# A change to a kernel

A Trainium2 kernel in raw Bass. Each change is traced through the code before it is run; then its result is given, and at the end why.

## The inputs

From the reference program:

~~~python
D_MODEL = 1024
BATCH = 1
SEQ = 512
DEPTH = 1
CHUNK = 64
N_LEFT_CHUNKS = 8
BAND = (N_LEFT_CHUNKS + 1) * CHUNK
D_MIX = D_MODEL
D_ATTN = D_MIX // 2
HEAD_DIM = 64
N_HEADS = D_ATTN // HEAD_DIM
D_POOL = D_MIX - D_ATTN
POOL_WINDOWS = (2, 4, 8, 16)
N_POOL_GROUPS = len(POOL_WINDOWS)
POOL_GROUP_DIM = D_POOL // N_POOL_GROUPS
REL_CLIP = 128
N_REL = 2 * REL_CLIP + 1
D_FF = 2816
D_IN = 3 * D_ATTN + D_POOL
EPS = 1e-6
NEG_INF = -1e30
N_DIFF_HEADS = 4
DIFF_HEAD_DIM = 64
DIFF_V_DIM = 2 * DIFF_HEAD_DIM
DIFF_WIDTH = N_DIFF_HEADS * DIFF_V_DIM
N_MLSTM_HEADS = 4
MLSTM_QK_DIM = 64
MLSTM_V_DIM = 128
MLSTM_WIDTH = N_MLSTM_HEADS * MLSTM_V_DIM
MIX_WIDTH = DIFF_WIDTH + MLSTM_WIDTH
CONV_WIDTH = 4
Q_BLOCK = 128
D_FF_2 = 4 * D_MODEL
ROPE_THETA = 10000.0
IN_WIDTH = sum(IN_SIZES)
IN_OFFSETS = tuple(int(o) for o in np.cumsum(IN_SIZES)[:-1])
CONV_CH = 2 * N_MLSTM_HEADS * MLSTM_QK_DIM
_drawn_inputs = setup_inputs
def setup_inputs(seed=0):
    out = dict(first_inputs(seed))
    for name, value in second_inputs(seed + 1).items():
        if name != "x":
            out[name + "_2"] = value
    return out
def setup_inputs(seed=0):
    import zlib
    import numpy as np
    out = dict(_drawn_inputs(seed))
    spreads = {}
    factors = {'q_norm': 4.405, 'k_norm': 4.821, 'conv_b_2': 8.0, 'b_igate_2': 8.0, 'lambda_k2_2': 6.17}
    for name, (base, spread) in spreads.items():
        noise = np.random.default_rng([zlib.crc32(name.encode()), seed]).standard_normal(out[name].shape)
        drawn = base * np.exp(spread * noise) if base else spread * noise
        out[name] = __import__('jax').numpy.asarray(drawn.astype(out[name].dtype))
    for name, factor in factors.items():
        out[name] = (out[name] * factor).astype(out[name].dtype)
    return out
~~~

## The kernel

This version passes the check below. Parts that the changes do not touch are left out, as marked.

~~~python
from contextlib import ExitStack
import numpy as np
import concourse.bass as bass
from concourse import mybir
ALU = mybir.AluOpType
ACT = mybir.ActivationFunctionType
F32 = mybir.dt.float32
F32R = mybir.dt.float32r
P = 128
S = 512
TT = S // P
D = 1024
DT = D // P
# ... lines 14 to 17 left out
HALF = 16
HEADS = 8
DH = 4
MH = 4
# ... lines 22 to 24 left out
RING = 4
BANKS = 4
AHEAD = 2
C_IDENT, C_FLIP, C_SWAP, C_HSUM, C_ONES, C_MASKT, C_CAUSAL = (128 * i for i in range(7))
# ... lines 29 to 58 left out
def numbered(sizes):
    first, n = {}, 0
    for name, size in sizes:
        first[name] = n
        n += size
    return first, n
FT = FF // P
FT2 = FF2 // P
BLK, NBLK = numbered([
# ... lines 68 to 72 left out
RES, NRES = numbered([
# ... lines 74 to 81 left out
GEN, _ = numbered([("f1", 8), ("m1", 8), ("f2", 8), ("m2", 8), ("f3", 8)])
SQ, _ = numbered([("f1", 8), ("m1", 8), ("f2", 8), ("m2", 16), ("post1", 8), ("f3", 8), ("post2", 8)])
SPREAD, _ = numbered([("f1", 1), ("m1", 1), ("f2", 1), ("m2", 2), ("post1", 1), ("f3", 1), ("post2", 1)])
# ... lines 85 to 87 left out
def build(nc, t):
    with ExitStack() as ctx:
# ... lines 90 to 154 left out
        with ExitStack() as s:
            max_rows = sb("max_rows", [36, S], F32R, s)
            sum_rows = sb("sum_rows", [36, S], F32R, s)
            rstd_rows = sb("rstd_rows", [36, S], F32R, s)
# ... lines 159 to 192 left out
        def turned_unit(h, q, low):
            first, step = (q + 1, 5) if h % 2 == 0 else (15 - 5 * q, 6)
            return turned[:, low, first:first + step * q + 1:step, :]
        def turned_keys(h, k, low):
            first = 6 * k + 1 if h % 2 == 0 else 5 * (3 - k)
            return turned[:, low, first:first + TT - k, :].rearrange("p b n -> p (b n)")
        bank = [ctx.enter_context(nc.psum_tensor(f"bank{i}", [P, S], F32)) for i in range(8)]
        landed = [sem(f"landed{r}") for r in range(RING)]
# ... lines 201 to 205 left out
        x_new, xt_hi, xt_lo = sem("x_new"), sem("xt_hi"), sem("xt_lo")
# ... lines 207 to 219 left out
        CI = lambda c, n=P, rows=P: const[0:rows, c:c + n]
        def split3(pe, out, a_hi, a_lo, b_hi, b_lo, start, stop, new_block=False):
            mm = pe.matmul(out, a_hi, b_hi, start=start, stop=False)
            if new_block:
                mm.then_inc(w_used, 1)
            pe.matmul(out, a_hi, b_lo, start=False, stop=False)
            return pe.matmul(out, a_lo, b_hi, start=False, stop=stop)
        def free_bank(pe, r, it=None, step=0):
            n = r - BANKS + 1
            if it is not None:
                pe.wait_ge(acc_free, it * step + n)
            elif n > 0:
                pe.wait_ge(acc_free, n)
        def block_ready(pe, b, it=None, step=0):
            pe.wait_ge(w_lo, b + 1 if it is None else it * step + (b + 1))
# ... lines 235 to 240 left out
        def w_tiles(b, width=P):
            hi, lo = w_high[b % RING], w_low[b % RING]
            return (hi[:].rearrange("p (k n) -> p k n", n=width), lo[:].rearrange("p (k n) -> p k n", n=width))
        def fetch(sp, b, src, it=None, step=0, width=P):
            if it is not None:
                sp.wait_ge(w_used, it * step + (b - RING + 1))
            elif b >= RING:
                sp.wait_ge(w_used, b - RING + 1)
            dst = w_raw[b % RING][:].rearrange("p (k n) -> p k n", n=width)
            nk = src.shape[1]
            sp.dma_start(dst[:, 0:nk, :], src).then_inc(landed[b % RING], 16)
        def sp_up(sp, name, mats, ht0, tiles):
            per = RING // len(mats)
            def turn(it):
                q = 0
                for j in range(per):
                    for m in mats:
                        b = BLK[name] + q
                        if it is None:
                            src = w_dram[m][:, :, (ht0 + j) * P:(ht0 + j + 1) * P]
                        else:
                            src = w_dram[m][:, :, bass.ds(it * (per * P) + (ht0 + j) * P, P)]
                        fetch(sp, b, src, it, RING)
                        q += 1
            first = 1 if BLK[name] < RING else 0
# ... lines 266 to 286 left out
        rel_pad_dram = nc.dram_tensor("rel_padded_rows", [HEADS, 384], F32).ap()
# ... lines 288 to 292 left out
        m_rturned, m_rows_hi, m_rows_lo = sem("m_rstd_turned"), sem("m_rows_hi"), sem("m_rows_lo")
# ... lines 294 to 312 left out
        m_bc, m_score, m_diag, m_exp, m_prod, m_phi, m_plo, m_pv, m_egr, m_nsq, m_ncp, m_dn, m_dsq, m_sqs, m_stat, m_std, m_rec, m_bcr, m_norm, m_hi, m_lo = (
# ... lines 314 to 319 left out
        def _(sp):
# ... lines 321 to 338 left out
            sp.wait_ge(w_used, b - RING + 1)
            gw = w_raw[b % RING][:].rearrange("p (k n) -> p k n", n=P)
            with nc.allow_non_contiguous_dma("eight columns of w_in_2"):
                sp.dma_start(gw[:, :, 0:MH], w_dram["w_in_2"][:, :, 3072:3076]).then_inc(landed[b % RING], 16)
# ... lines 343 to 360 left out
        def _(act):
            def load(dst, src):
                SMALL.append(1)
                with nc.allow_non_contiguous_dma("small vectors, once"):
                    act.dma_start(dst, src).then_inc(small_in, 16)
# ... lines 366 to 388 left out
            def split_hi(b, it=None, step=0):
                if it is None:
                    if b >= NBLK:
                        return
                    act.wait_ge(landed[b % RING], 16 * (b // RING + 1))
                    if b >= RING:
                        act.wait_ge(w_used, b - RING + 1)
                    if b == BLK["gate"]:
                        act.wait_ge(gate_in, 16)
                else:
                    act.wait_ge(landed[b % RING], it * (16 * step // RING) + 16 * (b // RING + 1))
                    act.wait_ge(w_used, it * step + (b - RING + 1))
                for piece in block_parts(b, it):
                    last = act.copy(piece(w_high[b % RING]), piece(w_raw[b % RING]))
                last.then_inc(w_hi, 1)
            def residual(sqk, n, g, dst):
                act.activation(dst[:, n, :], x[:, n, :], ACT.Identity, scale=gains[:, g, n:n + 1]).then_inc(xt_hi, 1)
                if sqk is not None:
                    square(sqk + n, x[:, n, :])
            def square(i, src, scale=1.0):
                if i >= 2:
                    act.wait_ge(sq_added, i - 1)
                act.activation(sq[:, i % 2, :], src, ACT.Square, scale=scale).then_inc(sq_ready, 1)
# ... lines 412 to 417 left out
            def up(name, dst, gated, head=None):
                per = 2 if gated else 4
                tiles = FT - HALF if (gated and name.endswith("1")) else HALF
                def turn(it):
                    for j in range(per):
                        c = HID[name] + j
                        val = lambda n: n if it is None else it * per + n
                        def nxt(q):
                            b = BLK[name] + q + AHEAD
# ... lines 427 to 439 stand in the diff
                            act.activation(ff_t[:, j % 2, :], ff_z[:, j % 2, :], ACT.Square).then_inc(t_ready, 1)
                            act.wait_ge(t_ready, val(c + 1))
                        act.copy(dst[:, bass.ds(idx, 1), :] if it is not None else dst[:, idx, :],
                                 ff_t[:, j % 2, :]).then_inc(hid_hi, 1)
                if head is not None:
                    head()
                    turn(None)
                with act.Fori(0 if head is None else 1, tiles // per) as it:
                    turn(it)
            def down(name, blocks, each=None):
                for n in range(DT):
                    for q in range(blocks):
                        split_hi(BLK[name] + n * blocks + q + AHEAD)
                    if each is not None:
# ... lines 454 to 462 left out
            for b in range(AHEAD):
                split_hi(b)
            act.wait_ge(gain_in, 16)
# ... lines 466 to 471 stand in the diff
                up(f"f{f}_up0", hid, True, head(f"f{f}"))
                down(f"f{f}_dn0", 2)
                up(f"f{f}_up1", hid, True)
                def each(n):
                    act.wait_ge(acc_free, RES[f"f{f}_dn1"] + n + 1)
                    if f == 1:
                        residual(SQ["m1"], n, 1, part[0])
                    else:
                        square(SQ["m2"] + 2 * n, y_tmp[:, n % 2, :])
                        act.wait_ge(x_new, n + 1)
                        residual(None, n, 4, part[0])
# ... lines 483 to 491 stand in the diff
                if i >= 2:
                    act.wait_ge(h_stat, i - 1)
                act.activation(head_sq[:, i % 2, :], qk_raw[:, i, :], ACT.Square).then_inc(y_sq, 1)
            for i in range(3):
                split_hi(BLK["v"] + i + AHEAD)
# ... lines 497 to 501 left out
            split_hi(BLK["v"] + 3 + AHEAD)
# ... lines 503 to 505 left out
            for i in range(TT):
                act.wait_ge(acc_ready, RES["v"] + i + 1)
                act.activation(part[2][:, i, :], bank[(RES["v"] + i) % BANKS][:], ACT.Identity,
                               scale=r_col[:, i:i + 1]).then_inc(ev_hi, 1)
            def toeplitz(h):
                if h >= 2:
                    act.wait_ge(b_mm, h - 1)
                src = rel_pad_dram[h:h + 1, 1:2].copy()
                src = bass.AP(src.tensor, src.offset, [[1, P], [128, 2], [1, P]])
                act.dma_start(toep[:, h % 2, :, :], src).then_inc(toep_in[h % 2], 16)
# ... lines 516 to 538 left out
            for u in range(4 * HEADS + 8):
                if u < 4 * HEADS and u % 8 == 4:
                    split_hi(BLK["u"] + u // 8 + AHEAD)
# ... lines 542 to 552 left out
            split_hi(BLK["poolw"] + AHEAD)
            for g in range(4):
                act.wait_ge(acc_ready, RES["poolw"] + g + 1)
                act.activation(part[1][:, 4 + g, :], bank[(RES["poolw"] + g) % BANKS][:], ACT.Identity,
                               scale=pool_gain[:, g:g + 1]).then_inc(ev_hi, 1)
            for n in range(DT):
# ... lines 559 to 564 stand in the diff
                act.copy(part[1][:, i, :], rope_c[:, i % 2, :]).then_inc(r_hi, 1)
            act.wait_ge(x_new, DT)
# ... lines 567 to 573 left out
            split_hi(BLK["gate"] + AHEAD)
# ... lines 575 to 580 left out
            for i in range(8):
                split_hi(BLK["dqk"] + i + AHEAD)
# ... lines 583 to 586 left out
            for i in range(4):
                split_hi(BLK["dv"] + i + AHEAD)
            for i in range(TT):
                act.wait_ge(acc_ready, RES["dv"] + i + 1)
                act.activation(part[2][:, i, :], bank[(RES["dv"] + i) % BANKS][:], ACT.Identity,
# ... lines 592 to 604 left out
            for w in range(4 * DH + 8):
                if w < 4 * DH:
                    if w % 2 == 0:
                        split_hi(BLK["mqk"] + w // 2 + AHEAD)
# ... lines 609 to 616 left out
            for i in range(2):
                split_hi(BLK["mv"] + i + AHEAD)
# ... lines 619 to 622 left out
            act.copy(rstd_rows[0:DH, :], bank[6][0:DH, :]).then_inc(e_rows_hi, 1)
# ... lines 624 to 629 left out
            for i in range(2, 4):
                split_hi(BLK["mv"] + i + AHEAD)
# ... lines 632 to 634 left out
            for i in range(TT):
                act.wait_ge(acc_ready, RES["mv"] + i + 1)
                act.activation(part[2][:, i, :], bank[(RES["mv"] + i) % BANKS][:], ACT.Identity,
# ... lines 638 to 653 left out
            def m_head(h):
                act.wait_ge(m_bc, 2 * h + 2)
                if h >= 1:
                    act.wait_ge(m_dn, h)
                act.activation(m_eg, bank[3][:], ACT.Exp).then_inc(m_egr, 1)
                act.wait_ge(m_pv, TT * (h + 1))
                if h >= 1:
                    act.wait_ge(m_stat, h)
                act.activation(m_sq, bank[h % 2][:], ACT.Square, scale=float(P) ** -0.5).then_inc(m_nsq, 1)
            def m_den_square(h):
# ... lines 664 to 683 stand in the diff
            act.wait_ge(x_spilled, 16)
            act.dma_start(x[:], x_spill[0]).then_inc(x_returned, 16)
            for n in range(DT):
                if n > 0:
# ... lines 688 to 693 stand in the diff
                residual(SQ["f3"], n, 6, part[1])
            act.dma_start(x_spill[1], x[:]).then_inc(x_spilled, 16)
            up("f3_up0", part[0], False, head("f3"))
            down("f3_dn0", 2)
            up("f3_up1", part[0], False)
            def last(n):
                if n == 0:
# ... lines 701 to 707 left out
            for n in range(DT):
                act.wait_ge(acc_ready, RES["final"] + n + 1)
                act.copy(out_tok[:, :, n * P:(n + 1) * P],
                         bank[(RES["final"] + n) % BANKS][:].rearrange("p (t d) -> p t d", t=TT)).then_inc(y_final, 1)
        @block.vector
        def _(dve):
# ... lines 714 to 718 left out
            def split_lo(b, it=None, step=0):
                if it is None:
                    if b >= NBLK:
                        return
                    dve.wait_ge(w_hi, b + 1)
                else:
                    dve.wait_ge(w_hi, it * step + (b + 1))
                for piece in block_parts(b, it):
                    last = dve.tensor_tensor(piece(w_low[b % RING]), piece(w_raw[b % RING]), piece(w_high[b % RING]).bitcast(F32),
                                             ALU.subtract)
                last.then_inc(w_lo, 1)
            def result(r):
                dve.wait_ge(acc_ready, r + 1)
                return bank[r % BANKS]
            def residual_lo(gen, n, g, dst):
                dve.wait_ge(xt_hi, GEN[gen] + n + 1)
                dve.scalar_tensor_tensor(dst[:, 8 + n, :], x[:, n, :], gains[:, g, n:n + 1], dst[:, n, :].bitcast(F32),
                                         ALU.mult, ALU.subtract).then_inc(xt_lo, 1)
            def norm_spread(col, n_diag):
                if n_diag > 0:
                    dve.wait_ge(bc_ready, n_diag)
                for i in range(TT):
                    last = dve.tensor_scalar(diag[:, i, :], CI(C_IDENT), r_col[:, col + i:col + i + 1], None, ALU.mult)
                last.then_inc(diag_ready, 1)
            def norm(name):
                dve.wait_ge(std_ready, SPREAD[name] + 1)
                link(dve.reciprocal(r_col[:, 0:TT], std_col[:, 0:TT]))
                norm_spread(0, SPREAD[name])
                dve.wait_ge(rstd_ready, SPREAD[name] + 1)
            def up(name, dst, gated, head=None):
                per = 2 if gated else 4
                tiles = FT - HALF if (gated and name.endswith("1")) else HALF
                def turn(it):
                    for j in range(per):
                        c = HID[name] + j
                        val = lambda n: n if it is None else it * per + n
                        rval = lambda n: n if it is None else it * BANKS + n
                        def nxt(q):
                            b = BLK[name] + q + AHEAD
                            split_lo(b) if it is None else split_lo(b, it, RING)
                        idx = j if it is None else it * per + j
                        place = dst[:, idx, :] if it is None else dst[:, bass.ds(idx, 1), :]
                        if gated:
# ... lines 762 to 768 stand in the diff
                            dve.wait_ge(s_ready, val(c + 1))
                            dve.tensor_tensor(ff_t[:, j % 2, :], ff_s[:, j % 2, :], ff_u[:, j % 2, :], ALU.mult).then_inc(t_ready, 1)
# ... lines 771 to 777 stand in the diff
                        dve.wait_ge(hid_hi, val(c + 1))
                        dve.tensor_tensor(low_of(dst, place, idx, it), ff_t[:, j % 2, :], place.bitcast(F32), ALU.subtract).then_inc(hid_done, 1)
                low_of = lambda d, place, idx, it: part[2][:, idx, :] if it is None else part[2][:, bass.ds(idx, 1), :]
                if head is not None:
                    head()
                    turn(None)
                with dve.Fori(0 if head is None else 1, tiles // per) as it:
                    turn(it)
            def down(name, blocks, each):
                for n in range(DT):
                    r = RES[name] + n
                    b = BLK[name] + n * blocks + AHEAD
                    if blocks == 2:
                        split_lo(b)
                    acc = result(r)
                    each(n, acc)
                    split_lo(b + blocks - 1)
# ... lines 795 to 801 left out
            for n in range(DT):
# ... lines 803 to 805 left out
                    residual_lo("f1", n - 1, 0, part[0])
# ... lines 807 to 812 stand in the diff
                                         lam_in[0:64, 2 * i + 1:2 * i + 2], ALU.mult)
# ... lines 814 to 820 left out
            def ffn(f, hid):
# ... lines 822 to 824 left out
                def one(n, acc):
                    add_half(n, acc)
                    residual_lo("m1", n, 1, part[0])
                def two(n, acc):
                    dve.scalar_tensor_tensor(y_tmp[:, n % 2, :], acc[:], 0.5, x[:, n, :], ALU.mult, ALU.add).then_inc(acc_free, 1)
                    dve.wait_ge(acc_free, RES["f2_dn1"] + n + 1)
                    dve.tensor_scalar(x[:, n, :], y_tmp[:, n % 2, :], gains[:, 3, n:n + 1], None, ALU.mult).then_inc(x_new, 1)
# ... lines 832 to 837 stand in the diff
                dve.memset(u_pad[:, g, 0:PAD], 0.0)
            dve.memset(win[:, 0, 0:PAD], 0.0)
            dve.memset(win[:, 1, 0:PAD], 0.0).then_inc(pads_zero, 1)
# ... lines 841 to 847 stand in the diff
                    dve.wait_ge(ev_hi, seen + i + 1)
                    dve.scalar_tensor_tensor(part[2][:, 4 + i, :], acc[:], r_col[:, col + i:col + i + 1],
                                             part[2][:, i, :].bitcast(F32), ALU.mult, ALU.subtract).then_inc(acc_free, 1)
            for i in range(3):
                split_lo(BLK["v"] + i + AHEAD)
# ... lines 853 to 861 left out
            for i in range(8):
# ... lines 863 to 867 left out
                if i == 0:
                    split_lo(BLK["v"] + 3 + AHEAD)
# ... lines 870 to 910 left out
            for u in range(4 * HEADS + 8):
# ... lines 912 to 921 left out
                if u < 4 * HEADS and u % 8 == 4:
                    split_lo(BLK["u"] + u // 8 + AHEAD)
# ... lines 924 to 931 left out
            split_lo(BLK["poolw"] + AHEAD)
# ... lines 933 to 937 left out
            for n in range(DT):
                acc = result(RES["out1"] + n)
# ... lines 940 to 945 stand in the diff
            link(dve.tensor_tensor(r_col[:, 2 * TT:3 * TT], r_col[:, 0:TT], r_col[:, 0:TT], ALU.mult))
# ... lines 947 to 950 left out
            norm_spread(TT, SPREAD["m2"])
            norm_spread(0, SPREAD["m2"] + 1)
# ... lines 953 to 959 left out
            split_lo(BLK["gate"] + AHEAD)
            for rows in (max_rows, sum_rows, rstd_rows):
# ... lines 962 to 988 left out
            for i in range(8):
                split_lo(BLK["dqk"] + i + AHEAD)
# ... lines 991 to 997 left out
            for i in range(3):
                split_lo(BLK["dv"] + i + AHEAD)
# ... lines 1000 to 1054 left out
            for i in range(2):
                split_lo(BLK["mv"] + i + AHEAD)
            def rstd_rows_lo(src, hi_sem, lo_sem):
                dve.wait_ge(hi_sem, 1)
                dve.tensor_tensor(rstd_rows[32:32 + MH, :], src[0:MH, :], rstd_rows[0:MH, :].bitcast(F32), ALU.subtract).then_inc(lo_sem, 1)
# ... lines 1060 to 1073 left out
            for i in range(2, 4):
                split_lo(BLK["mv"] + i + AHEAD)
# ... lines 1076 to 1091 left out
            def m_head(h):
                dve.wait_ge(m_pv, TT * (h + 1))
                dve.wait_ge(m_egr, h + 1)
                if h >= 1:
                    dve.wait_ge(m_sqs, h)
                link(dve.scalar_tensor_tensor(m_den, bank[6][:], -1.0, m_eg, ALU.mult, ALU.max))
                dve.tensor_tensor(m_den, bank[6][:], m_den, ALU.max).then_inc(m_dn, 1)
                dve.wait_ge(m_nsq, h + 1)
                dve.tensor_copy(m_num[:, h, :], bank[h % 2][:]).then_inc(m_ncp, 1)
            def m_sum(h):
                dve.wait_ge(m_nsq, h + 1)
# ... lines 1103 to 1123 stand in the diff
                    dve.wait_ge(m_lo, h - 1)
                link(dve.scalar_tensor_tensor(m_full[:, h % 2, :], m_num[:, h, :], mlstm_gain[:, h:h + 1],
                                              bank[4 + h % 2][:], ALU.mult, ALU.mult))
                dve.wait_ge(mo_sig, h + 1)
                dve.tensor_tensor(m_full[:, h % 2, :], m_full[:, h % 2, :], sig[:, h, :], ALU.mult).then_inc(m_norm, 1)
                dve.wait_ge(m_hi, h + 1)
                dve.tensor_tensor(part[0][:, 8 + h, :], m_full[:, h % 2, :], part[0][:, h, :].bitcast(F32), ALU.subtract).then_inc(m_lo, 1)
            for n in range(DT):
                if n > 0:
# ... lines 1133 to 1138 stand in the diff
                if n == 0:
                    dve.wait_ge(x_unit, DT)
                dve.tensor_tensor(x[:, n, :], x[:, n, :], mixed[:, n, :], ALU.add).then_inc(x_new, 1)
                if n >= 1:
                    residual_lo("f3", n - 1, 6, part[1])
            residual_lo("f3", DT - 1, 6, part[1])
            up("f3_up0", part[0], False, lambda: norm("f3"))
            def first(n, acc):
                if n == 0:
                    dve.wait_ge(x_spilled, 32)
                dve.tensor_copy(x[:, n, :], acc[:]).then_inc(acc_free, 1)
            down("f3_dn0", 2, first)
# ... lines 1151 to 1158 left out
        def _(pool):
# ... lines 1160 to 1164 left out
            def add_square(i, which, first):
                pool.wait_ge(sq_ready, i + 1)
                if first:
# ... lines 1168 to 1177 left out
            sum_squares("m1")
            for g in range(4):
                pool.wait_ge(acc_free, RES["u"] + g + 1)
                pool.wait_ge(pads_zero, 1)
                src = u_pad[:, g, :]
                for k in range(g + 1):
                    dst = win[:, k % 2, :]
                    link(pool.tensor_tensor(dst[:, PAD:], src[:, PAD:], src[:, PAD - 2 ** k:PAD - 2 ** k + S], ALU.add))
                    src = dst
                link(pool.tensor_tensor(src[:, PAD:2 * PAD], src[:, PAD:2 * PAD], const[:, C_POOL + 16 * g:C_POOL + 16 * (g + 1)], ALU.mult))
                link(pool.tensor_scalar(src[:, PAD:], src[:, PAD:], 0.5 ** (g + 1), None, ALU.mult))
                pool.tensor_tensor(u_pad[:, g, PAD:], src[:, PAD:], u_pad[:, g, PAD:], ALU.subtract).then_inc(pool_done, 1)
# ... lines 1190 to 1210 left out
        def _(pe):
            def parts(region, k):
                return part[region][:, k, :], part[region][:, 8 + k, :]
            def finish(mm):
                mm.then_inc(acc_ready, 1)
            def norm_stat(name, sums=1):
                pe.wait_ge(sq_added, SQ[name] + DT * sums)
                for s_ in range(sums):
                    for i in range(TT):
                        mm = pe.matmul(bank[4][:, s_ * TT + i:s_ * TT + i + 1], sq_sum[:, s_, i * P:(i + 1) * P],
                                       const[:, C_ONES:C_ONES + 1], start=True, stop=True)
                mm.then_inc(stat_ready, 1)
            def norm_spread(name, extra=0):
                n = SPREAD[name] + extra
                pe.wait_ge(diag_ready, n + 1)
                if n > 0:
                    pe.wait_ge(rstd_ready, n)
# ... lines 1228 to 1254 stand in the diff
                    turn(it)
            def down(name, blocks, hid, h0, tiles):
                def turn(it):
                    for j in range(BANKS):
                        r = RES[name] + j
                        free_bank(pe, r, it, BANKS)
                        for c in range(blocks):
                            b = BLK[name] + j * blocks + c
                            block_ready(pe, b, it, BANKS * blocks)
                            def need(k):
                                if k == 0:
                                    pe.wait_ge(hid_done, h0 + tiles - 2)
                                if k == tiles - 2:
                                    pe.wait_ge(hid_done, h0 + tiles)
                            nk = min(8, tiles - 8 * c)
                            mm = tile(b, r, lambda k: (part[hid][:, k, :], part[2][:, k, :]), 8 * c, nk, 8 - nk, c == 0, c == blocks - 1, need=need)
# ... lines 1271 to 1278 stand in the diff
                    if after is not None:
                        after(i)
            def values(name, region, after=None):
                for j in range(4):
                    b = BLK[name] + j
                    block_ready(pe, b)
                    hi, lo = w_tiles(b, S)
                    for kk in range(2):
                        k = 2 * j + kk
                        x_hi, x_lo = parts(region, k)
                        for i in range(TT):
                            if k == 0:
                                free_bank(pe, RES[name] + i)
                            mm = split3(pe, bank[(RES[name] + i) % BANKS][:], x_hi[:, i * P:(i + 1) * P], x_lo[:, i * P:(i + 1) * P],
                                        hi[:, kk, :], lo[:, kk, :], k == 0, k == DT - 1, kk == 0 and i == 0)
                            if k == DT - 1:
                                finish(mm)
                    if after is not None:
                        after(j)
            pe.wait_ge(x_in, 32)
            for n in range(DT):
                free_bank(pe, RES["input"] + n)
                for i in range(TT):
                    mm = pe.transpose(bank[(RES["input"] + n) % BANKS][:, i * P:(i + 1) * P],
                                      x_tok[:, i, n * P:(n + 1) * P], CI(C_IDENT))
                finish(mm)
# ... lines 1305 to 1308 left out
            def norm_steps(name):
                return (lambda: norm_stat(name), lambda: norm_spread(name))
            def ffn(f, region, hid):
                src = lambda k: parts(region, k)
                up(f"f{f}_up0", src, True, f"f{f}", norm_steps(f"f{f}"))
                down(f"f{f}_dn0", 2, hid, HID[f"f{f}_up0"], HALF)
                up(f"f{f}_up1", src, True)
                down(f"f{f}_dn1", 1, hid, HID[f"f{f}_up1"], FT - HALF)
            ffn(1, 0, 1)
            def head_stat(i):
                pe.wait_ge(y_sq, i + 1)
                for t_ in range(TT):
                    c = 2 * HEADS * t_ + 2 * i
                    mm = pe.matmul(bank[4][:, c:c + 2], head_sq[:, i % 2, t_ * P:(t_ + 1) * P], const[:, C_HSUM:C_HSUM + 2],
                                   start=True, stop=True)
                mm.then_inc(h_stat, 1)
            def turn_rstd(dst, n, ready, done):
                pe.wait_ge(ready, 1)
                for t_ in range(TT):
# ... lines 1328 to 1339 stand in the diff
                        head_stat(i)
                if j == 1:
                    turn_rstd(bank[5], 2 * HEADS, h_rec, h_turned)
# ... lines 1343 to 1350 left out
            def side_steps(name, first, last, src):
                for step in range(first, last):
                    i, k = divmod(step, DT)
                    b = BLK[name] + i
                    hi, lo = w_tiles(b)
                    if k == 0:
                        block_ready(pe, b)
                        pe.wait_ge(acc_free, RES[name] + i)
                    x_hi, x_lo = src(k)
                    mm = split3(pe, bank[3][:], hi[:, k, :], lo[:, k, :], x_hi, x_lo, k == 0, k == DT - 1, k == 0)
                    if k == DT - 1:
                        finish(mm)
# ... lines 1363 to 1368 left out
            def a_scores(u):
# ... lines 1370 to 1375 left out
                split3(pe, bank[4 + u % 2][:, 0:n], part[1][rows_, qt, q * P:(q + 1) * P], part[1][rows_, 8 + qt, q * P:(q + 1) * P],
                       part[1][rows_, kt, 0:n], part[1][rows_, 8 + kt, 0:n], True, True).then_inc(a_score, 1)
            def turn_probs(u, probs, ready, lo_sem, done):
# ... lines 1379 to 1382 left out
                for k in range(q + 1):
                    place = k if h % 2 == 0 else q - k
                    mm = pe.transpose(bank[6 + u % 2][:, place * P:(place + 1) * P], probs[:, k * P:(k + 1) * P], CI(C_IDENT))
                mm.then_inc(done, 1)
            def weigh_values(h, k, col, lo_sem, done, copied):
# ... lines 1388 to 1391 left out
                mm = split3(pe, bank[h % 2][:, k * P:], part[2][:, k, col:col + P], part[2][:, 4 + k, col:col + P],
                            turned_keys(h, k, 0), turned_keys(h, k, 1), k == 0, k == TT - 1)
                if k == TT - 1:
                    mm.then_inc(done, 1)
# ... lines 1396 to 1399 left out
            for u in range(4 * HEADS + 8):
                if u < 4 * HEADS:
                    a_scores(u)
                    first = u // 8 * 8 + (0, 2, 4, 5, 6, 7, 8, 8, 8)[u % 8]
# ... lines 1404 to 1414 left out
            hi, lo = w_tiles(BLK["poolw"])
# ... lines 1416 to 1428 left out
            finish(tile(BLK["gate"], RES["gate"], x_in2, need=lambda k: pe.wait_ge(xt_lo, GEN["m2"] + k + 1), m=36))
# ... lines 1430 to 1435 left out
            def after_dqk(i):
# ... lines 1437 to 1439 left out
                if i == 6:
                    pe.wait_ge(g_rows, 1)
                    pe.wait_ge(rstd_ready, SPREAD["m2"] + 2)
                    for j in range(TT):
                        mm = pe.transpose(bank[5][:, j * MH:(j + 1) * MH], scan[:, 2, j * P:(j + 1) * P], const[0:MH, C_IDENT:C_IDENT + MH])
                    mm.then_inc(g_turn, 1)
# ... lines 1446 to 1460 left out
            def head_sums(dst, h, squares):
                for t_ in range(TT):
                    mm = pe.matmul(dst[:, MH * t_ + h:MH * t_ + h + 1], squares[:, t_ * P:(t_ + 1) * P], const[:, C_ONES:C_ONES + 1],
                                   start=True, stop=True)
                return mm
            def spread4(dst, h, rows):
                return pe.matmul(dst[:], select4[:, P * h:P * (h + 1)], rows[:], start=True, stop=True)
# ... lines 1468 to 1490 left out
            def after_mv(j):
                if j == 0:
                    turn_rstd(bank[6], DH, e_rec, e_rturned)
                if j == 1:
                    pe.wait_ge(e_rows_lo, 1)
                for h in ((), (0, 1), (2, 3), ())[j]:
                    if h >= 2:
                        pe.wait_ge(e_full, h - 1)
                    spread4(bank[4 + h % 2], h, rstd_rows).then_inc(e_bc, 1)
            values("mv", 0, after_mv)
            def m_spread_max(h):
                if h >= 1:
                    pe.wait_ge(m_exp, TT * h)
                spread4(bank[2], h, max_rows).then_inc(m_bc, 1)
            def m_spread_sum(h):
                if h >= 1:
                    pe.wait_ge(m_egr, h)
                spread4(bank[3], h, sum_rows).then_inc(m_bc, 1)
            def m_scores(u):
# ... lines 1510 to 1514 left out
                split3(pe, bank[4 + u % 2][:, 0:S - k * P], part[1][rows_, 8 + kt, k * P:(k + 1) * P], part[1][rows_, kt, k * P:(k + 1) * P],
                       part[1][rows_, 8 + qt, k * P:], part[1][rows_, qt, k * P:], True, True).then_inc(m_score, 1)
            def m_values(u):
                h, k = divmod(u, TT)
                pe.wait_ge(m_plo, u + 1)
                if k == 0 and h >= 2:
                    pe.wait_ge(m_ncp, h - 1)
                split3(pe, bank[h % 2][:, k * P:], part[2][:, k, P * h:P * (h + 1)], part[2][:, 4 + k, P * h:P * (h + 1)],
                       part[2][:, 8 + k, k * P:], part[2][:, 12 + k, k * P:], k == 0, k == TT - 1)
                if k == 0 and h >= 1:
                    pe.wait_ge(m_dn, h)
                pe.matmul(bank[6][:, k * P:], ones_r[:], part[2][:, 8 + k, k * P:], start=(k == 0), stop=False)
                pe.matmul(bank[6][:, k * P:], ones_r[:], part[2][:, 12 + k, k * P:], start=False, stop=(k == TT - 1)).then_inc(m_pv, 1)
            def m_stat_of(h):
                pe.wait_ge(m_sqs, h + 1)
                head_sums(bank[7], h, m_sq).then_inc(m_stat, 1)
            pe.wait_ge(acc_free, RES["mv"] + TT)
# ... lines 1532 to 1554 stand in the diff
                if k < 4:
# ... lines 1556 to 1562 stand in the diff
            up("f3_up0", src, False, "f3", norm_steps("f3"))
            down("f3_dn0", 2, 0, HID["f3_up0"], HALF)
            up("f3_up1", src, False)
            down("f3_dn1", 2, 0, HID["f3_up1"], HALF)
            norm_stat("post2")
            norm_spread("post2")
            for n in range(DT):
                free_bank(pe, RES["final"] + n) if n < 4 else pe.wait_ge(y_final, n - 3)
                pe.wait_ge(x_new, 2 * DT + n + 1)
                for i in range(TT):
                    mm = pe.transpose(bank[(RES["final"] + n) % BANKS][:, i * P:(i + 1) * P], x[:, n, i * P:(i + 1) * P], CI(C_IDENT))
                finish(mm)
# ... lines 1575 to 1592 left out
~~~

## The check

Each version is built for the chip and then run in the instruction-level simulator with its race detector on. The run must end, and the outputs must be finite and agree with the reference within bounds. A version can fail by a data race, a semaphore race, a deadlock, NaN or inf, wrong values, a read of memory that it has not written, or a refusal by the build. The simulator fills memory that was never written with NaN and refuses most reads of bytes that still belong to an earlier tile.

## Change 1, to the kernel above

~~~diff
--- before.py
+++ after.py
@@ -427,13 +427,15 @@
                             split_hi(b) if it is None else split_hi(b, it, RING)
                         idx = j if it is None else it * per + j
                         if gated:
-                            nxt(2 * j)
+                            if it is not None or j > 0:
+                                nxt(2 * j)
                             act.wait_ge(z_ready, val(c + 1))
                             act.activation(ff_s[:, j % 2, :], ff_z[:, j % 2, :], ACT.Silu).then_inc(s_ready, 1)
                             nxt(2 * j + 1)
                             act.wait_ge(t_ready, val(c + 1))
                         else:
-                            nxt(j)
+                            if it is not None or j > 0:
+                                nxt(j)
                             act.wait_ge(acc_free, val(RES[name] + j + 1))
                             if c >= 2:
                                 act.wait_ge(hid_done, val(c - 1))
@@ -466,6 +468,7 @@
             for n in range(DT):
                 act.wait_ge(acc_free, RES["input"] + n + 1)
                 residual(SQ["f1"], n, 0, part[0])
+            split_hi(2)
             act.wait_ge(lam_summed, 1)
             act.activation(lam_ex[:], bank[5][:, 0:2], ACT.Exp).then_inc(ev_hi, 1)
             def ffn(f, hid):
@@ -483,9 +486,11 @@
                         square(SQ["m2"] + 2 * n + 1, x[:, n, :])
                 down(f"f{f}_dn1", 1, each)
             ffn(1, part[1])
+            split_hi(BLK["qk"] + 2)
             act.copy(head_select[:], const[0:48, C_HROW:C_HROW + 2 * S]).then_inc(select_made, 1)
             for i in range(8):
-                split_hi(BLK["qk"] + i + AHEAD)
+                if i > 0:
+                    split_hi(BLK["qk"] + i + AHEAD)
                 if i == 0:
                     head("m1")()
                 act.wait_ge(acc_free, RES["qk"] + i + 1)
@@ -559,6 +564,7 @@
                 split_hi(BLK["out1"] + n + AHEAD)
                 act.wait_ge(acc_free, RES["out1"] + n + 1)
                 residual(SQ["f2"], n, 2, part[0])
+            split_hi(BLK["f2_up0"] + 2)
             ffn(2, part[1])
             def rope_hi(act, i):
                 act.wait_ge(r_full, i + 1)
@@ -664,20 +670,21 @@
                 act.wait_ge(m_dn, h + 1)
                 act.activation(m_den, m_den, ACT.Square, scale=(EPS / P) ** 0.5).then_inc(m_dsq, 1)
             m_expo(0)
-            for u in range(MH * TT + 2):
+            for u in range(MH * TT + 3):
                 if u + 1 < MH * TT:
                     m_expo(u + 1)
                 if u < MH * TT:
                     m_high(u)
-                if u >= 4 and (u - 4) % TT == 0:
-                    m_head((u - 4) // TT)
+                if u == 9:
+                    split_hi(BLK["out2"] + 2)
                 if u >= 5 and (u - 5) % TT == 0:
-                    m_den_square((u - 5) // TT)
+                    m_head((u - 5) // TT)
+                if u >= 6 and (u - 6) % TT == 0:
+                    m_den_square((u - 6) // TT)
             act.wait_ge(m_stat, MH)
             act.activation(head_std[:, 0:TT * MH], bank[7][:, 0:TT * MH], ACT.Sqrt).then_inc(m_std, 1)
             act.wait_ge(m_rturned, 1)
             act.copy(rstd_rows[0:MH, :], bank[7][0:MH, :]).then_inc(m_rows_hi, 1)
-            split_hi(BLK["out2"] + AHEAD)
             for h in range(MH):
                 act.wait_ge(m_norm, h + 1)
                 act.copy(part[0][:, h, :], m_full[:, h % 2, :]).then_inc(m_hi, 1)
@@ -688,6 +695,7 @@
                     split_hi(BLK["out2"] + n + AHEAD)
                 act.wait_ge(acc_free, RES["out2"] + n + 1)
                 square(SQ["post1"] + n, mixed[:, n, :])
+            split_hi(BLK["f3_up0"] + 2)
             head("post1")()
             for n in range(DT):
                 act.wait_ge(x_new, DT + n + 1)
@@ -762,7 +770,8 @@
                             r = RES[name] + 2 * j
                             dve.wait_ge(acc_ready, rval(r + 1))
                             dve.tensor_tensor(ff_z[:, j % 2, :], bank[r % BANKS][:], rstd[:], ALU.mult).then_inc(z_ready, 1)
-                            nxt(2 * j)
+                            if it is not None or j > 0:
+                                nxt(2 * j)
                             dve.wait_ge(acc_ready, rval(r + 2))
                             dve.tensor_tensor(ff_u[:, j % 2, :], bank[(r + 1) % BANKS][:], rstd[:], ALU.mult).then_inc(acc_free, 2)
                             dve.wait_ge(acc_free, rval(r + 2))
@@ -771,7 +780,8 @@
                             nxt(2 * j + 1)
                         else:
                             r = RES[name] + j
-                            nxt(j)
+                            if it is not None or j > 0:
+                                nxt(j)
                             dve.wait_ge(acc_ready, rval(r + 1))
                             dve.scalar_tensor_tensor(ff_z[:, j % 2, :], bank[r % BANKS][:], 0.0, rstd[:],
                                                      ALU.max, ALU.mult).then_inc(acc_free, 1)
@@ -807,6 +817,7 @@
                 if n in (1, 2):
                     split_lo(n - 1)
             residual_lo("f1", DT - 1, 0, part[0])
+            split_lo(2)
             dve.wait_ge(small_in, 16 * len(SMALL))
             for i in range(2):
                 last = dve.tensor_tensor(lam_pr[0:64, i:i + 1], lam_in[0:64, 2 * i:2 * i + 1],
@@ -832,6 +843,7 @@
                     residual_lo("m2", n, 4, part[0])
                 down(f"f{f}_dn1", 1, one if f == 1 else two)
             ffn(1, part[1])
+            split_lo(BLK["qk"] + 2)
             norm("m1")
             dve.tensor_copy(head_rows[:], const[0:48, C_HROW:C_HROW + S]).then_inc(select_made, 1)
             for g in range(4):
@@ -841,7 +853,8 @@
             for i in range(8):
                 acc = result(RES["qk"] + i)
                 dve.tensor_tensor(qk_raw[:, i, :], acc[:], rstd[:], ALU.mult).then_inc(acc_free, 1)
-                split_lo(BLK["qk"] + i + AHEAD)
+                if i > 0:
+                    split_lo(BLK["qk"] + i + AHEAD)
             def values_lo(name, col, seen):
                 for i in range(TT):
                     acc = result(RES[name] + i)
@@ -940,6 +953,7 @@
                 dve.tensor_tensor(x[:, n, :], acc[:], x[:, n, :], ALU.add).then_inc(acc_free, 1)
                 residual_lo("f2", n, 2, part[0])
                 split_lo(BLK["out1"] + n + AHEAD)
+            split_lo(BLK["f2_up0"] + 2)
             ffn(2, part[1])
             dve.wait_ge(std_ready, SPREAD["m2"] + 1)
             link(dve.reciprocal(r_col[:, 0:TT], std_col[:, 0:TT]))
@@ -1103,21 +1117,22 @@
                 dve.wait_ge(m_dsq, h + 1)
                 dve.tensor_tensor(m_sq, m_sq, m_den, ALU.add).then_inc(m_sqs, 1)
             m_diag_of(0)
-            for u in range(MH * TT + 3):
+            for u in range(MH * TT + 4):
                 if u + 1 < MH * TT and u % TT == TT - 1:
                     m_diag_of(u // TT + 1)
                 if u < MH * TT:
                     m_weigh(u)
                 if 1 <= u <= MH * TT:
                     m_low(u - 1)
-                if u >= 4 and (u - 4) % TT == 0:
-                    m_head((u - 4) // TT)
-                if u >= 6 and (u - 6) % TT == 0:
-                    m_sum((u - 6) // TT)
+                if u == 9:
+                    split_lo(BLK["out2"] + 2)
+                if u >= 5 and (u - 5) % TT == 0:
+                    m_head((u - 5) // TT)
+                if u >= 7 and (u - 7) % TT == 0:
+                    m_sum((u - 7) // TT)
             dve.wait_ge(m_std, 1)
             dve.reciprocal(head_rstd[:, 0:TT * MH], head_std[:, 0:TT * MH]).then_inc(m_rec, 1)
             rstd_rows_lo(bank[7], m_rows_hi, m_rows_lo)
-            split_lo(BLK["out2"] + AHEAD)
             for h in range(MH):
                 dve.wait_ge(m_bcr, h + 1)
                 if h >= 2:
@@ -1133,6 +1148,7 @@
                     split_lo(BLK["out2"] + n + AHEAD)
                 acc = result(RES["out2"] + n)
                 dve.tensor_copy(mixed[:, n, :], acc[:]).then_inc(acc_free, 1)
+            split_lo(BLK["f3_up0"] + 2)
             norm("post1")
             for n in range(DT):
                 link(dve.scalar_tensor_tensor(mixed[:, n, :], mixed[:, n, :], gains[:, 5, n:n + 1], rstd[:], ALU.mult, ALU.mult))
@@ -1228,27 +1244,45 @@
                 for i in range(TT):
                     mm = pe.matmul(bank[5][:, i * P:(i + 1) * P], CI(C_ONES), diag[:, i, :], start=True, stop=True)
                 mm.then_inc(bc_ready, 1)
-            def tile(b, r, src, k0=0, nk=8, skip=0, start=True, stop=True, need=None, order=None, m=P, very_first=False):
+            def tile(b, r, src, k0=0, nk=8, skip=0, start=True, stop=True, need=None, m=P):
                 hi, lo = w_tiles(b)
-                order = order or list(range(nk))
-                for k in order:
+                for k in range(nk):
                     if need is not None:
                         need(k0 + k)
                     x_hi, x_lo = src(k0 + k)
                     mm = split3(pe, bank[r % BANKS][0:m, :], hi[:, skip + k, 0:m], lo[:, skip + k, 0:m], x_hi, x_lo,
-                                start and k == order[0], stop and k == order[-1], k == order[0] and not very_first)
+                                start and k == 0, stop and k == nk - 1, k == 0)
                 return mm
+            def side_by_side(name, tiles, k, src, need=None, very_first=False):
+                if need is not None:
+                    need(k)
+                x_hi, x_lo = src(k)
+                for j in range(tiles):
+                    b, r = BLK[name] + j, RES[name] + j
+                    if k == 0:
+                        block_ready(pe, b)
+                        free_bank(pe, r)
+                    hi, lo = w_tiles(b)
+                    new = (j == 0 and not very_first) if k == 0 else (k == DT - 1 and j > 0)
+                    mm = split3(pe, bank[r % BANKS][:], hi[:, k, :], lo[:, k, :], x_hi, x_lo, k == 0, k == DT - 1, new)
+                    if k == DT - 1:
+                        finish(mm)
             def up(name, src, gated, gen=None, after=()):
                 tiles = 2 * (FT - HALF if name.endswith("1") else HALF) if gated else HALF
                 def turn(it):
-                    for q in range(RING):
+                    side = 0
+                    if it is None:
+                        side = 2 if gated else 3
+                        for k in range(DT):
+                            side_by_side(name, side, k, src, lambda k: pe.wait_ge(xt_lo, GEN[gen] + k + 1), BLK[name] == 0)
+                        after[0]()
+                    for q in range(side, RING):
                         b, r = BLK[name] + q, RES[name] + q
                         block_ready(pe, b, it, RING)
                         free_bank(pe, r, it, RING)
-                        need = (lambda k: pe.wait_ge(xt_lo, GEN[gen] + k + 1)) if it is None and q == 0 else None
-                        finish(tile(b, r, src, need=need, very_first=b == 0 and it is None))
-                        if it is None and q < len(after):
-                            after[q]()
+                        finish(tile(b, r, src))
+                        if it is None and q == side:
+                            after[1]()
                 if gen is not None:
                     turn(None)
                 with pe.Fori(0 if gen is None else 1, tiles // RING) as it:
@@ -1271,8 +1305,8 @@
                         finish(mm)
                 with pe.Fori(0, DT // BANKS) as it:
                     turn(it)
-            def columns(name, n, src, after=None, need=None):
-                for i in range(n):
+            def columns(name, n, src, after=None, need=None, first=0):
+                for i in range(first, n):
                     block_ready(pe, BLK[name] + i)
                     free_bank(pe, RES[name] + i)
                     finish(tile(BLK[name] + i, RES[name] + i, src, need=need if i == 0 else None))
@@ -1328,12 +1362,15 @@
                     mm = pe.transpose(dst[0:n, t_ * P:(t_ + 1) * P], head_rstd[:, n * t_:n * (t_ + 1)], CI(C_IDENT))
                 mm.then_inc(done, 1)
             def after_qk(i):
-                if i < 2:
-                    norm_steps("m1")[i]()
+                if i == 2:
+                    norm_spread("m1")
                 if i >= 3:
                     head_stat(i - 3)
             x_in1 = lambda k: parts(0, k)
-            columns("qk", 8, x_in1, after_qk, need=lambda k: pe.wait_ge(xt_lo, GEN["m1"] + k + 1))
+            for k in range(DT):
+                side_by_side("qk", 2, k, x_in1, lambda k: pe.wait_ge(xt_lo, GEN["m1"] + k + 1))
+            norm_stat("m1")
+            columns("qk", 8, x_in1, after_qk, first=2)
             def after_v(j):
                 if j == 0:
                     for i in range(5, 8):
@@ -1532,23 +1569,18 @@
             pe.wait_ge(c_lo, 4)
             pe.wait_ge(e_full, DH)
             m_spread_max(0)
-            for u in range(MH * TT + 4):
+            for u in range(MH * TT + 2):
                 if u < MH * TT:
                     m_scores(u)
-                    if u % TT == 1:
+                    if u % TT == 2:
                         m_spread_sum(u // TT)
                     if u % TT == 3 and u // TT + 1 < MH:
                         m_spread_max(u // TT + 1)
-                if 1 <= u <= MH * TT:
-                    m_values(u - 1)
-                if u >= 7 and (u - 7) % TT == 0:
-                    m_stat_of((u - 7) // TT)
-            turn_rstd(bank[7], MH, m_rec, m_rturned)
-            pe.wait_ge(m_rows_lo, 1)
-            for h in range(MH):
-                if h >= 2:
-                    pe.wait_ge(m_norm, h - 1)
-                spread4(bank[4 + h % 2], h, rstd_rows).then_inc(m_bcr, 1)
+                if 2 <= u < MH * TT + 2:
+                    m_values(u - 2)
+                if u >= 8 and (u - 8) % TT == 0:
+                    m_stat_of((u - 8) // TT)
+            m_stat_of(MH - 1)
             def mix2(k):
                 return (part[1][:, 4 + k, :], part[1][:, 12 + k, :]) if k < 4 else (part[0][:, k - 4, :], part[0][:, 4 + k, :])
             def mix2_in(k):
@@ -1556,7 +1588,23 @@
                     pe.wait_ge(e_lo, k + 1)
                 else:
                     pe.wait_ge(m_lo, k - 3)
-            columns("out2", 8, mix2, need=mix2_in)
+            def m_rstd_spread(h):
+                if h >= 2:
+                    pe.wait_ge(m_norm, h - 1)
+                spread4(bank[4 + h % 2], h, rstd_rows).then_inc(m_bcr, 1)
+            pe.wait_ge(m_ncp, MH)
+            pe.wait_ge(m_egr, MH)
+            side_by_side("out2", 3, 0, mix2, mix2_in)
+            turn_rstd(bank[7], MH, m_rec, m_rturned)
+            side_by_side("out2", 3, 1, mix2, mix2_in)
+            pe.wait_ge(m_rows_lo, 1)
+            for h in range(MH):
+                m_rstd_spread(h)
+                if h in (1, 2):
+                    side_by_side("out2", 3, h + 1, mix2, mix2_in)
+            for k in range(4, DT):
+                side_by_side("out2", 3, k, mix2, mix2_in)
+            columns("out2", 8, mix2, first=3)
             norm_stat("post1")
             norm_spread("post1")
             src = lambda k: parts(1, k)
~~~

### Trace

1. The hunks in order.
- ACT `up`: the first `nxt` of the peeled turn (`it is None`, j = 0) is skipped, gated and ungated.
- ACT early splits are added: block 2, `qk`+2, `f2_up0`+2, `f3_up0`+2. `qk` i = 0 skips its split.
- ACT mLSTM loop: one more trip, `m_head` and `m_den_square` one later, `out2`+2 split at u = 9.
- DVE: the same skips and early splits; `m_head` and `m_sum` one trip later.
- PE `tile` loses `order` and `very_first`. `side_by_side` is new (accumulators by RES, ring slots, `w_used`, `acc_free`).
- PE `up`: 2 tiles (gated) or 3 (ungated) run side by side, then `after[0]`, then the rest, with `after[1]` after tile q == side.
- PE `columns` gains `first`; `qk` runs 2 side by side.
- PE mLSTM: values two trips behind scores, `m_spread_sum` at u % 4 == 2, last `m_stat_of` after the loop. `out2` runs 3 side by side, interleaved with the rstd spread on banks 4, 5 and 7.

2. `w_used` counting. An increment on a block's first matmul of its run tells that the previous block is done, since the Trainium skill says matmuls complete in program order. With 3 tiles, `new` holds at k = 0 for j = 0 (previous block) and at k = 7 for j = 1 and j = 2. At k = 7, j = 1 the last matmuls of tile 0 are already issued, so the increment is due. Tile 2 is counted by the next `tile` at its k == 0. That makes 3 for 3 blocks plus the carry. `very_first` removes the increment for block 0 only. The count agrees with the old one.

3. Gated peel, f1. Are blocks 0, 1 and 2 split before PE needs them? `for b in range(AHEAD): split_hi(b)` and the new `split_hi(2)` / `split_lo(2)` give `w_lo` = 3 before `head`. PE side = 2 waits `w_lo` 1 and 2, then runs `norm_stat`, then q = 2 waits `w_lo` 3, then `norm_spread`. Block 3 is needed only at q = 3, after the spread, so `norm` on DVE can return and `nxt(1)` splits block 3. The f1 order moves; f2 has the same form with `f2_up0`+2 placed ahead of `ffn(2, ...)`, whose `w_used` need (`f2_up0`-1) is met when the last `out1` block begins.

4. `qk`. PE runs tiles 0 and 1 together, then `norm_stat`, then `columns(first=2)`: block `qk`+2 is pre-split, and after it i == 2 runs `norm_spread("m1")`. DVE stands in `norm("m1")` until that, then splits `qk`+3 at i = 1. PE asks for `qk`+3 only after the spread. `head_stat(i - 3)` gives 0 to 4 as before. This closes.

5. mLSTM loop. Can the shifted waits cycle? For h = 1: PE u = 5 runs `m_values(3)`, giving `m_pv` 4. ACT u = 5 first runs `m_expo(6)`, and PE issues `m_scores(6)` at u = 6 before `m_spread_sum(1)` waits `m_egr` 1. ACT then reaches `m_head(0)`. No cycle there. Ends: PE u = 17 runs `m_values(15)`; ACT u = 17 and 18 run `m_head(3)` and `m_den_square(3)`; DVE u = 17 and 19 run `m_head(3)` and `m_sum(3)`. PE `m_stat_of` runs at u = 8, 12 and 16 for heads 0 to 2, then `m_stat_of(3)` waits `m_sqs` 4. All four heads are covered.

6. `out2` banks. Side tiles take three of banks 0 to 3, which held `m_bc` and the values. `m_ncp` 4 covers the DVE copy of banks 0 and 1 (it follows `m_nsq`, ACT's read), `m_egr` 4 covers bank 3, and bank 2's reads by `m_expo` precede the `m_plo` values already waited on, as far as the printed lines show; the body of `m_expo` is left out. Splits: mv supplies `out2`+0 and +1, u = 9 supplies `out2`+2, whose `w_used` need is `out2`-1, met at the start of the last mv block. `mix2_in` for k ≥ 4 waits `m_lo` 1 to 4, produced after `m_bcr`, which PE has issued by then. It terminates.

7. Ungated peel, `f3_up0`. Which blocks are split before the norm? In the `out2` loop ACT and DVE split `out2`+n+2 for n = 1 to 7, i.e. up to `out2`+9 = `f3_up0`+1. The new `split_hi(BLK["f3_up0"] + 2)` and `split_lo(BLK["f3_up0"] + 2)` add one. With B = BLK["f3_up0"], `w_lo` stands at B + 3.

8. PE there: `side = 2 if gated else 3`, so side = 3. The three tiles wait `w_lo` B + 1 to B + 3, then `after[0]()` is `norm_stat("f3")`. The loop `range(3, 4)` gives q = 3: `block_ready(pe, b, it, RING)` with b = B + 3 waits `w_lo` ≥ B + 4. Only after that tile does `if it is None and q == side: after[1]()` run `norm_spread("f3")`. Who splits block B + 3? It is `nxt(1)`, since q + AHEAD = 3, in trip j = 1 of DVE's `turn(None)`, and `head()` stands before `turn(None)`.

9. DVE's head is `lambda: norm("f3")`, which ends with `dve.wait_ge(rstd_ready, SPREAD[name] + 1)`. The rstd rows are made from bank 5, which PE fills in `norm_spread` (`mm.then_inc(bc_ready, 1)`); the line that raises `rstd_ready` is left out, but PE's own wait `rstd_ready` ≥ n before rewriting bank 5 fixes it as the reader of that bank, once per spread. So the seventh increment needs PE's `norm_spread("f3")`.

10. Does another line split B + 3 sooner? Between the B + 2 split and `up` DVE has `norm("post1")`, the `mixed` loop and `residual_lo`, with no `split_lo`. ACT has `head("post1")`, the residuals and a DMA. In ACT's own turn j = 0 skips `nxt`, then `act.wait_ge(acc_free, val(RES[name] + j + 1))` needs DVE's turn too. The cycle is: PE waits for `w_lo` B + 4, DVE's split stands behind `rstd_ready`, `rstd_ready` stands behind PE's `norm_spread`. In the old order the spread followed block 1, so it had no need of block 3.

11. Weighing. Gated peels and `qk` pair two side tiles with one pre-split block, and the spread follows that block; the mLSTM and `out2` orders close. The ungated peel pairs three side tiles with a spread after the fourth, whose block was never split ahead. The cycle holds on every schedule, and no earlier fault was found. The run is expected to stop with PE, DVE and ACT all waiting at `f3_up0`.

Verdict before the run: it deadlocks (chance of passing: 4 in 100).

### Result

The version deadlocked.

~~~text
DeadlockException: Deadlock detected!
simulate(): machine quiescent with 7 timeline(s) still parked — deadlock:
  Core 0: ACT waits for PE, PE waits for DVE, DVE waits for ACT.
  The program has branches, so an instruction said to be still to come may never run.
  Core 0: ACT is stuck at I-2189 (TensorCopy, kernel.py:417): bc_ready (Sem127) is 6 and must be >= 7. PE I-9355 (Matmult, kernel.py:1245) would add 1, but comes 29 instructions after I-9325, where PE is stuck; 1 more instruction would add to it.
  Core 0: PE is stuck at I-9325 (EventSemaphore, just before kernel.py:222): w_lo (Sem114) is 197 and must be >= 198. DVE I-4532 (TensorTensor, kernel.py:735) would add 1, but comes 3 instructions after I-4527, where DVE is stuck; 40 more instructions would add to it.
  Core 0: DVE is stuck at I-4527 (EventSemaphore, just before kernel.py:786): rstd_ready (Sem128) is 6 and must be >= 7. ACT I-2189 (TensorCopy, kernel.py:417) would add 1, but ACT is stuck at it; 1 more instruction would add to it.
  Core 0: PL is stuck at I-5121 (TensorCopy, kernel.py:1184): sq_ready (Sem121) is 56 and must be >= 57. ACT I-2482 (Activation, kernel.py:411) would add 1, but comes 131 instructions after I-2189, where ACT is stuck; 7 more instructions would add to it.
  Core 0: SP is stuck at I-10218 (FusedRegOps, just before kernel.py:251): w_used (Sem115) is 196 and must be >= 197. PE I-9326 (Matmult, kernel.py:222) would add 1, but comes 1 instruction after I-9325, where PE is stuck; 24 more instructions would add to it.
~~~

## Trying a fix

Steps 8 to 10 found it: PE's `w_lo` 197 of 198 is B + 4 with B = 194, DVE's `rstd_ready` 6 of 7 precedes that split, and ACT's `bc_ready` 6 of 7 awaits the spread. The ungated spread must precede q = 3; the three side tiles stay.

~~~diff
--- before.py
+++ after.py
@@ -1277,4 +1277,6 @@
                             side_by_side(name, side, k, src, lambda k: pe.wait_ge(xt_lo, GEN[gen] + k + 1), BLK[name] == 0)
                         after[0]()
+                        if not gated:
+                            after[1]()
                     for q in range(side, RING):
                         b, r = BLK[name] + q, RES[name] + q
@@ -1282,5 +1284,5 @@
                         free_bank(pe, r, it, RING)
                         finish(tile(b, r, src))
-                        if it is None and q == side:
+                        if it is None and gated and q == side:
                             after[1]()
                 if gen is not None:
~~~

The ungated spread now needs only `diag_ready` and the earlier `rstd_ready`, neither of which rests on block B + 3. DVE then leaves `norm`, consumes tile 0 and splits B + 3 at j = 1, whose `w_used` need B was met at the first side matmul. Spread and `w_used` counts are unchanged, and gated peels keep their order. The remaining risk is a fault in the part of the run after `f3_up0` that the stop hid, or a wrong value from earlier. Chance of passing: 91 in 100.

The patched version passed the check.

The run confirms that with the ungated spread ahead of q = 3 the cycle is gone and nothing after `f3_up0` fails; the patched version was not run on a chip. The patch cures the fault and keeps three side tiles. It gives up the tile that ran between `norm_stat` and `norm_spread`. By the code, setting `side` to 2 for ungated peels would also mend it, since the spread would then follow the pre-split block B + 2, at the price of the third side tile; that was not run. The two hunks were tested only together.

## Why change 1 failed

A norm's spread may stand behind a tile on PE only if that tile's block is split without waiting for the same norm. The rule is the code's own wait order: `head()` stands before `turn(None)` on the splitting engines. Before the change `after[q]()` ran the spread at q = 1, behind a block that was already split. The engines wait on semaphores, so a chip would likely hang as well (not run).

The trace in hindsight. The forecast before the run was right, and step 10 decided it: no other `split_lo` reaches block `f3_up0`+3 before DVE's `norm("f3")`. The count in steps 7 and 8 holds.

Step 9 inferred from PE's wait, without the line, that the reader of bank 5 raises `rstd_ready` once per spread; the message agrees and names ACT's `TensorCopy`.

Steps 5, 6 and 9 rested in part on left-out lines, in step 5 the body of `m_expo`. The first result settles that the gated peels, `qk`, mLSTM and `out2` orders did not stall before `f3_up0`. The patched version leaves those orders as they were and passes, so no wrong value or race from them was hidden by the stop.

To carry over. When tiles are merged ahead of a norm step, count which weight block the last tile before that step needs, and check that its split does not stand behind the same norm on the splitting engines.
